# A change to a kernel

A Trainium2 kernel in raw Bass. Each change is traced through the code before it is run; then its result is given, and at the end why.

## The inputs

From the reference program:

~~~python
D_MODEL = 1024
BATCH = 1
SEQ = 512
DEPTH = 1
DEC_BATCH = 1
DEC_SEQ = 1024
PAST_LEN = 128
D_RNN = 1280
N_LRU_BLOCKS = 8
LRU_BLOCK = D_RNN // N_LRU_BLOCKS
LRU_C = 8.0
LRU_CONV_W = 4
LRU_CONV_PAD = (2, 1)
HEAD_DIM = 128
N_HEADS = D_MODEL // HEAD_DIM
N_KV_HEADS = 2
GROUP = N_HEADS // N_KV_HEADS
WINDOW = 128
BLOCK = 128
N_BUCKETS = 32
MAX_DISTANCE = 128
Q_DIM = N_HEADS * HEAD_DIM
KV_DIM = N_KV_HEADS * HEAD_DIM
D_FF = 3 * D_MODEL
FFN_CONV_W = 3
FFN_CONV_PAD = (1, 1)
ALPHA = (2.0 * DEPTH) ** 0.25
BETA = (8.0 * DEPTH) ** -0.25
LN_EPS = 1e-5
NEG_INF = -1e30
SPLIT_SIZES = (D_RNN, D_RNN, Q_DIM, KV_DIM, KV_DIM, D_MODEL, D_MODEL)
SPLIT_IDX = tuple(sum(SPLIT_SIZES[:i + 1]) for i in range(len(SPLIT_SIZES) - 1))
D_IN = sum(SPLIT_SIZES)
V_OFF = 2 * D_RNN + Q_DIM + KV_DIM
kernel_name = "hybrid_rglru_swa_encoder"
~~~

The reference program's inputs, by name, type and shape:

~~~text
x_prompt: float32 [1, 512, 1024]
x_sample: float32 [1, 1024, 1024]
rel_table: float32 [32, 8]
w_in: float32 [1, 1024, 6144]
b_in: float32 [1, 6144]
w_lru_conv: float32 [1, 4, 1280]
b_lru_conv: float32 [1, 1280]
w_rg_a: float32 [1, 2, 8, 160, 160]
b_rg_a: float32 [1, 2, 8, 160]
w_rg_x: float32 [1, 2, 8, 160, 160]
b_rg_x: float32 [1, 2, 8, 160]
lru_lambda: float32 [1, 2, 1280]
w_lru_out: float32 [1, 1280, 1024]
attn_sink: float32 [1, 8]
w_attn_out: float32 [1, 1024, 1024]
w_o: float32 [1, 1024, 1024]
b_o: float32 [1, 1024]
ln1_g: float32 [1, 1024]
ln1_b: float32 [1, 1024]
w_up: float32 [1, 1024, 6144]
b_up: float32 [1, 6144]
w_ffn_conv: float32 [1, 3, 6144]
b_ffn_conv: float32 [1, 6144]
w_down: float32 [1, 3072, 1024]
b_down: float32 [1, 1024]
ln2_g: float32 [1, 1024]
ln2_b: float32 [1, 1024]
~~~

## The kernel

This version passes the check below. Parts that the changes do not touch are left out, as marked.

~~~python
import math
from contextlib import ExitStack, contextmanager
import numpy as np
import concourse.bass as bass
from concourse import mybir
F32 = mybir.dt.float32
F32R = mybir.dt.float32r
ALU = mybir.AluOpType
ACT = mybir.ActivationFunctionType
P = 128
D_MODEL = 1024
KD = D_MODEL // P
# ... lines 13 to 34 left out
SEQS = (1024, 512)
NAMES = ("x_sample", "x_prompt")
TMAX = max(SEQS)
# ... lines 38 to 82 left out
for _q in range(len(SEQS)):
# ... lines 84 to 89 left out
    USE.append(_use)
    TOTAL.append(_count)
def use(q, phase, n, g=0):
    return USE[q][phase, n] + (SLOT.count(SLOT[n]) * g if phase == "mlp" else 0)
def build(nc, A, out):
    ctx = ExitStack()
    with ctx:
        base = 16512
        spot = [base]
        def place(name, shape, dtype=F32, at=None):
            size = int(np.prod(shape[1:])) * 4
            if at is None:
                at = spot[0]
                spot[0] = at + (size + 127) // 128 * 128
                assert spot[0] <= 229344, (name, spot[0])
            return nc.alloc_sbuf_tensor_at(name, shape, dtype, offset=at)
        def part(start):
            spot[0] = start
# ... lines 108 to 113 left out
        at_gs = spot[0]
        gs_raw = place("gs_raw", [96, GATEW])
        gs = place("gs", [96, GATEW], F32R)
        at_x = spot[0]
        wide = [place(f"X{n}", [P, KD, TMAX], F32R) for n in "HL"]
        turn = spot[0]
        decay_p = small[:, 0:2 * RT]
        decay_n = small[:, 2 * RT:4 * RT]
        q_bias = small[:, 4 * RT:4 * RT + HEADS]
        sm = 4 * RT + HEADS
        lam_t = [small[:, 160 + 2 * RT * i:160 + 2 * RT * (i + 1)] for i in range(4)]
        part(at_x)
        narrow = [place(f"X{n}1", [P, KD, SEQS[1]], F32R) for n in "HL"]
        x_in1 = place("x_in1", [P, KD, SEQS[1]])
        part(at_x + 32 * 1024)
        narrow_yr = [place(f"YR{n}1", [P, RT - BLOCKS, SEQS[1]], F32R) for n in "HL"]
        part(at_x + 44 * 1024)
        lanes = [place(f"W{i}", [P, 2, SLAB], F32R) for i in (5, 6)]
        part(turn + 64 * 1024)
        x_in = [place("x_in", [P, KD, TMAX]), x_in1]
        X = [wide, narrow]
        part(turn)
        u_raw = place("u_raw", [P, TMAX + 4])
        u = [place(f"u{i}", [P, TMAX]) for i in range(2)]
        u_head = place("u_head", [P, TMAX], F32R)
        u_tail = place("u_tail", [P, TMAX], F32R)
        u_stack = place("u_stack", [96, TMAX], F32R)
        at_sig = spot[0]
        sig = [place(f"sig{i}", [P, TMAX]) for i in range(4)]
        tau = [[place(f"tau{n}{i}", [P, TMAX]) for i in range(2)] for n in range(2)]
        sq = place("sq", [P, TMAX])
        gelu_g = place("gelu_g", [P, TMAX])
        sig_rest = place("sig_rest", [P, TMAX])
        ur = place("ur", [P, TMAX])
        ur_head = place("ur_head", [P, TMAX], F32R)
        ur_tail = place("ur_tail", [P, TMAX], F32R)
        gelu_gr = place("gelu_gr", [P, TMAX])
        sigr = [place(f"sigr{i}", [P, TMAX]) for i in range(4)]
        part(at_sig)
        onehot = place("onehot", [33, RELW])
        rel_tab = place("rel_tab", [33, HEADS * P])
        rel_row = place("rel_row", [P, HEADS, RELW])
        part(turn)
        QH = place("QH", [P, GROUP, TMAX], F32R)
        QL = place("QL", [P, GROUP, TMAX], F32R)
        KH = place("KH", [P, TMAX], F32R)
        KL = place("KL", [P, TMAX], F32R)
        VH = place("VH", [P, TMAX // P, P], F32R)
        VL = place("VL", [P, TMAX // P, P], F32R)
        qkv = [place(f"qkv{i}", [P, TMAX]) for i in range(2)]
        bias = place("bias", [P, GROUP, BAND])
        probs = [place(f"probs{i}", [P, GROUP, BAND]) for i in range(2)]
        PTH = place("PTH", [P, 3, CH], F32R)
        PTL = place("PTL", [P, 3, CH], F32R)
        AOH = [place(f"AOH{i}", [P, CH], F32R) for i in range(2)]
        AOL = [place(f"AOL{i}", [P, CH], F32R) for i in range(2)]
        mix_out = [place(f"mix_out{i}", [P, TMAX]) for i in range(2)]
        part(turn)
        AT = [[place(f"AT{n}", [P, KD, TMAX], F32R) for n in "HL"]]
        YR = [[place(f"YR{n}", [P, RT - BLOCKS, TMAX], F32R) for n in "HL"], narrow_yr]
        gate_in = [[place(f"gate_in{i}", [P, TMAX]) for i in range(2)]]
        z_out = [[place(f"z_out{i}", [P, TMAX]) for i in range(2)]]
        z_in = [[place(f"z_in{i}", [P, TMAX]) for i in range(2)]]
# ... lines 177 to 184 stand in the diff
        at_h = spot[0]
        HH = place("HH", [P, FG, TMAX], F32R)
        HL = place("HL", [P, FG, TMAX], F32R)
        at_v = spot[0]
        v_raw = place("v_raw", [P, TMAX + 2])
        g_raw = place("g_raw", [P, TMAX + 2])
        v_conv = place("v_conv", [P, TMAX])
        g_conv = place("g_conv", [P, TMAX])
        squares = g_conv
        eps = small[:, 112:113]
        for i in range(2, 5):
            W.append(place(f"W{i}", [P, 2, D_MODEL], F32R))
        W += lanes
        part(at_v)
        g2 = place("g2", [P, D_MODEL])
        part(at_v + 2 * TMAX * 4)
        b2 = place("b2", [P, D_MODEL])
        part(at_h + 3 * TMAX * 4)
        g1_row = place("g1_row", [P, D_MODEL])
        part(at_h + (FG + 2) * TMAX * 4)
        down_row = place("down_row", [P, D_MODEL])
        b1_row = place("b1_row", [P, D_MODEL])
        for k in range(6):
            part(turn + 64 * 1024 + k * 8192 if k < 2 else at_h + (k - 2) * 8192)
            wo[0].append(place(f"wo{k}", [P, 2, D_MODEL], F32R))
        slabs = [W + z for z in wo]
        def half(q, slot, t):
            return slabs[q][slot][:, t, :]
        bo_row = acc[:, TMAX // P - 1, :]
        part(at_w)
        x_tok = [place(f"x_tok{i}", [P, SLAB])[:, 0:D_MODEL] for i in range(4)]
        part(at_gs)
        x1 = [place(f"x1{i}", [P, CH]) for i in range(2)]
        ps = ctx.enter_context(nc.psum_tensor("ps", [P, 8, CH], F32))
        def scratch(name, shape, dtype=F32):
            return nc.dram_tensor(name, shape, dtype).ap()
        w_split = scratch("w_split", (SLABS_SEQ, P, 2, SLAB))
        gs_dram = scratch("gs_dram", (BLOCKS, 96, GATEW))
        rel_dram = nc.dram_tensor("rel_dram", (HEADS, P, RELW), F32).ap()
        gate_dram = [scratch(f"gate_dram{q}", (16, P, T)) for q, T in enumerate(SEQS)]
        yh_dram = [scratch(f"yh_dram{q}", (RT, P, T)) for q, T in enumerate(SEQS)]
# ... lines 226 to 232 stand in the diff
            every = []
            def __init__(self, name):
                self.sem = sem(name)
                PerSeq.every.append(self.sem)
            def __getitem__(self, q):
                return self.sem
        def of_each(name):
            return [sem(f"{name}_{q}") for q in range(len(SEQS))]
        raw_in = [sem(f"raw_in{i}") for i in range(2)]
        stack_in = sem("stack_in")
        split_begun = sem("split_begun")
        w_saved = [sem(f"w_saved{i}") for i in range(5)]
        wo_saved = sem("wo_saved")
        gs_saved = sem("gs_saved")
        w_landed = [sem(f"w_landed{i}") for i in range(13)]
        split_done = sem("split_done")
        pool_step = sem("pool_step")
        slab_done = sem("slab_done")
        consts_in = sem("consts_in")
        consts_ready = sem("consts_ready")
        rel_mm = sem("rel_mm")
        rel_evac = sem("rel_evac")
        rel_stored = sem("rel_stored")
        exp_lam = sem("exp_lam")
        dve_step = sem("dve_step")
        act_step = sem("act_step")
        phase_end = sem("phase_end")
        x_landed = [sem(f"x_landed{i}") for i in range(KD // 2)]
        x_head_done = sem("x_head_done")
        x_split = sem("x_split")
        cleared = sem("cleared")
        pads_clear = of_each("pads_clear")
        proj_evac = of_each("proj_evac")
        gate_full = of_each("gate_full")
        gate_evac = of_each("gate_evac")
        raw_read = of_each("raw_read")
        u_split = of_each("u_split")
        stack_moved = of_each("stack_moved")
        rest_moved = of_each("rest_moved")
        conv_begun = of_each("conv_begun")
        input_gated = of_each("input_gated")
        decay_done = of_each("decay_done")
        q_ready = of_each("q_ready")
        root_done = of_each("root_done")
        scan_done = of_each("scan_done")
        y_ready = of_each("y_ready")
        y_stored = of_each("y_stored")
        mix_taken = PerSeq("mix_taken")
        mix_stored = [PerSeq(f"mix_stored{i}") for i in range(2)]
        qkv_evac = PerSeq("qkv_evac")
        qkv_split = PerSeq("qkv_split")
        bias_in = PerSeq("bias_in")
        v_turned = PerSeq("v_turned")
        v_split = PerSeq("v_split")
        scores_full = PerSeq("scores_full")
        scores_out = PerSeq("scores_out")
        shift_ready = PerSeq("shift_ready")
        exp_done = PerSeq("exp_done")
        probs_ready = PerSeq("probs_ready")
# ... lines 292 to 302 left out
        z_stored = [PerSeq(f"z_stored{i}") for i in range(2)]
        z_loaded = [PerSeq(f"z_loaded{i}") for i in range(2)]
        prod_taken = PerSeq("prod_taken")
# ... lines 306 to 350 left out
        def end_phase(eng, number, wait=True):
# ... lines 352 to 375 left out
        slab_at = {e: i for i, e in enumerate(order_lru)}
        proj_at = {e: i for i, e in enumerate([e for e in order_lru if e[0] != "gates"])}
        channel_at = {e[1:]: i for i, e in enumerate([e for e in order_lru if e[0] == "u"])}
        def feature_tile(h, jj):
            return BLOCKS + h if jj == REST_TILE else HALF * h + jj
        def behind_gates(h, jj):
            at = slab_at[("gates", h, jj)] + 1
            out = []
            while at < len(order_lru) and order_lru[at][0] != "gates":
                out.append(order_lru[at])
# ... lines 386 to 388 left out
        def out_before(q):
            return sum(T // P // 2 for T in SEQS[:q])
# ... lines 391 to 396 left out
        def stack_rests(eng, q, T, h, jj):
            eng.wait_ge(u_split[q], channel_at[(h, REST_TILE)] + 1)
            rows = slice(REST * jj, REST * (jj + 1))
            for n, src in enumerate((ur_head, ur_tail, ur_head)):
# ... lines 401 to 415 left out
        with nc.Block() as block:
            @block.sync
            def _(sp):
# ... lines 419 to 435 left out
                T = SEQS[0]
                width_of = [GATEW if e[0] == "gates" else D_MODEL for e in order_lru]
                for n, (kind, h, jj) in enumerate(order_lru):
# ... lines 439 to 483 left out
                T = SEQS[1]
                mlp_end = first_slab(0, "mlp") + 12 * (NG - 1) + 3
                last_gates = None
                for n, (kind, h, jj) in enumerate(order_lru):
# ... lines 488 to 526 left out
            def _(pool):
                order = Order(pool, pool_step)
                pool.sem_inc(split_done, 2)
                def split(s, slot, landed, width, saves):
# ... lines 531 to 535 left out
                    order(pool.tensor_scalar(half(0, slot, 0)[:, 0:width], raw[slot][:, 0:width], 1.0, 1.0, ALU.mult, ALU.mult))
                    return pool.tensor_tensor(half(0, slot, 1)[:, 0:width], raw[slot][:, 0:width],
                                              half(0, slot, 0)[:, 0:width].bitcast(F32), ALU.subtract)
                def split_stack(landed):
# ... lines 540 to 543 left out
                    order(pool.tensor_scalar(gs[:, :], gs_raw[:, :], 1.0, 1.0, ALU.mult, ALU.mult))
# ... lines 545 to 547 left out
                if True:
                    q, T = 0, SEQS[0]
                    s0 = first_slab(q, "lru")
                    gate = 0
                    for n, (kind, h, jj) in enumerate(order_lru):
# ... lines 553 to 568 left out
                    for k in range(KD):
# ... lines 570 to 577 left out
                        order(pool.tensor_scalar(head, raw[k % 2][:, 0:D_MODEL], 1.0, 1.0, ALU.mult, ALU.mult))
# ... lines 579 to 581 left out
                    def split_mlp(s, n, landed, free, saves):
# ... lines 583 to 588 left out
                        order(pool.tensor_scalar(half(0, slot, 0)[:, 0:D_MODEL], raw[n % 2][:, 0:D_MODEL], 1.0, 1.0, ALU.mult, ALU.mult))
# ... lines 590 to 606 left out
                q, T = 1, SEQS[1]
# ... lines 608 to 617 left out
            def _(pe):
# ... lines 619 to 621 left out
                def product(group, T, nk, lhs, rhs, ready=None):
                    last = None
                    for k in range(nk):
                        if ready:
                            ready(k)
                        for n, (wl, xl) in enumerate(((0, 0), (0, 1), (1, 0))):
# ... lines 628 to 643 left out
                for q, T in enumerate(SEQS):
# ... lines 645 to 655 left out
                    def gates(h, jj):
# ... lines 657 to 663 left out
                        for m in range(5):
# ... lines 665 to 668 left out
                            for i, (wl, xl) in enumerate(((0, 0), (0, 1), (1, 0))):
# ... lines 670 to 696 left out
                    for kv in range(KV):
# ... lines 698 to 725 left out
                        def scores(n, heads):
                            lo, hi = max(0, n - 1), min(nb, n + 2)
                            blk = kv * nb + n
                            for hd in heads:
# ... lines 730 to 734 left out
                                for i, (a, b) in enumerate(((QH, KH), (QH, KL), (QL, KH))):
# ... lines 736 to 738 left out
                        def mixture_gates(n, side):
# ... lines 740 to 747 left out
                            for k in range(KD):
                                for i, (wl, xl) in enumerate(((0, 0), (0, 1), (1, 0))):
# ... lines 750 to 770 left out
                        def mix_values(n):
# ... lines 772 to 776 left out
                            for i in range(hi - lo):
                                pe.wait_ge(pt_split[q], before + i + 1)
                                for j, (a, b) in enumerate(((VH, PTH), (VH, PTL), (VL, PTH))):
# ... lines 780 to 796 left out
                    for m in range(KD):
                        pe.wait_ge(prod_taken[q], m + 1)
# ... lines 799 to 803 left out
                    for m in range(KD):
                        pe.wait_ge(prod_taken[q], KD + m + 1)
# ... lines 806 to 811 left out
                    def mixed_out(tt, k):
                        pair = pair_of(tt)
                        for n, (wl, xl) in enumerate(((0, 0), (0, 1), (1, 0))):
# ... lines 815 to 827 left out
                    for k in range(KD):
                        slab_in(q, "w_o", k)
                        pe.wait_ge(mix_split[q], k + 3)
                        for tt in range(nt // 2):
                            if k == 0 and tt >= 2:
                                pe.wait_ge(prod_taken[q], 2 * KD + tt - 1)
# ... lines 834 to 836 left out
                    for tt in range(nt // 2, nt):
                        if tt >= 4:
                            pe.wait_ge(res_taken[q], tt - 3)
                        else:
                            pe.wait_ge(prod_taken[q], 2 * KD + tt - 1)
# ... lines 842 to 859 left out
                    def up_half(n, side):
# ... lines 861 to 864 left out
                        for k in range(KD):
# ... lines 866 to 870 left out
                            for i, (wl, xl) in enumerate(((0, 0), (0, 1), (1, 0))):
# ... lines 872 to 875 left out
                    def down_part(g, tt, kk):
# ... lines 877 to 879 left out
                        for n, (wl, xl) in enumerate(((0, 0), (0, 1), (1, 0))):
# ... lines 881 to 925 left out
                    if q + 1 < len(SEQS):
                        q += 1
                        for n in range(AHEAD):
                            pe.wait_ge(down_added[q - 1], nt * NG + n)
                            project(n, SEQS[q], "lru", n,
# ... lines 931 to 934 left out
            def _(act):
                order = Order(act, act_step)
                A1 = nc.scalar.activation
                def psum(group, T):
                    return ps[:, 2 * group:2 * group + T // CH, :].rearrange("p a b -> p (a b)")
# ... lines 940 to 942 left out
                def load_x(q):
                    for i in range(KD // 2):
                        act.dma_start(x_in[q][:, 2 * i:2 * i + 2, 0:SEQS[q]],
                                      A[f"xT{q}"][2 * i:2 * i + 2, :, :].rearrange("k p t -> p k t")).then_inc(x_landed[i], 16)
                def head_of_x(q, k):
                    act.wait_ge(x_landed[k // 2], 16 * (q + 1))
                    A1(X[q][0][:, k, 0:SEQS[q]], x_in[q][:, k, 0:SEQS[q]], ACT.Copy).then_inc(x_head_done, 1)
# ... lines 950 to 953 left out
                for q, T in enumerate(SEQS):
# ... lines 955 to 969 left out
                    def take_projection(e, dst, func, b):
                        n = proj_at[e]
                        act.wait_ge(slab_done, s0 + slab_at[e] + 3)
                        A1(dst, psum(n % 2, T), func, bias=b).then_inc(proj_evac[q], 1)
# ... lines 974 to 1073 left out
                    for kv in range(KV):
# ... lines 1075 to 1078 left out
                        for n in range(6):
# ... lines 1080 to 1086 left out
                            src = psum(QKV_GROUP[kv][n], T)
# ... lines 1088 to 1093 left out
                        mix_gate(LEAD_AT[kv], s0 + KV_AT[kv] + 6, psum(2, T))
# ... lines 1095 to 1104 left out
                            A1(stat[:, 12:16], stat[:, 16:20], ACT.Exp).then_inc(exp_done[q], 1)
                        def fills(n):
                            return [MIX_AT[kv] + f for f in range(n * per_block, min(FILLS[kv], (n + 1) * per_block))]
                        def heads_of(n):
                            lo, hi = max(0, n - 1), min(nb, n + 2)
                            blk = kv * nb + n
                            before = kv * pt_before(nb, nb) + pt_before(n, nb)
                            if blk:
                                act.wait_ge(attn_full[q], blk)
                            for i in range(hi - lo):
                                act.wait_ge(probs_turned[q], before + i + 1)
                                A1(PTH[:, i, :], ps[:, 4 + i, :], ACT.Copy).then_inc(pt_head[q], 1)
                            for m in fills(n):
                                half = (m - MIX_AT[kv]) % per_block
                                mix_gate(m, s0 + FILL_AT[kv] + m - MIX_AT[kv],
                                         psum(1, T) if per_block == 1 else ps[:, 2 + half, :])
                            act.wait_ge(attn_full[q], blk + 1)
                            if blk >= 2:
                                act.wait_ge(ao_stored[blk % 2][q], 32 * (blk // 2))
                            A1(AOH[blk % 2][:, :], ps[:, 7, :], ACT.Copy).then_inc(ao_head[q], 1)
                        def store(n):
                            blk = kv * nb + n
                            act.wait_ge(ao_split[q], blk + 1)
                            for dst, src in ((ah_dram[q], AOH), (al_dram[q], AOL)):
                                act.dma_start(dst[GROUP * kv:GROUP * (kv + 1), :, n * P:(n + 1) * P].rearrange("h p t -> p h t"),
                                              src[blk % 2][:, :].bitcast(F32).rearrange("p (h t) -> p h t", h=GROUP)).then_inc(ao_stored[blk % 2][q], 16)
                        exps(0)
                        for n in range(nb):
                            if n + 1 < nb:
                                exps(n + 1)
                            heads_of(n)
                            for m in fills(n):
                                store_mix_gate(m)
                            if n:
                                store(n - 1)
                            if kv == KV - 1 and fills(n) and not fills(n + 1):
                                for i in range(BLOCKS // 2):
                                    for dst, src in zip(X[q], (yh_dram, yl_dram)):
                                        for k in (2 * i, 2 * i + 1):
                                            act.dma_start(dst[:, k, 0:T].bitcast(F32), src[q][k, :, :]).then_inc(y_in[i][q], 16)
                        store(nb - 1)
                    for k in range(2):
                        act.wait_ge(ao_stored[k][q], 32 * nb)
                        act.wait_ge(mix_stored[k][q], 16 * 8)
                    act.wait_ge(act_step, order.count)
                    end_phase(act, end_of(q, "attn"))
                    for dst, src in zip(YR[q], (yh_dram, yl_dram)):
                        act.dma_start(dst[:, :, 0:T].bitcast(F32), src[q][BLOCKS:RT, :, :].rearrange("k p t -> p k t")).then_inc(y_in[4][q], 16)
                    def load_gate(i):
                        act.dma_start(gate_in[q][i % 2][:, 0:T], gate_dram[q][i, :, :]).then_inc(gate_loaded[i % 2][q], 16)
                    load_gate(0)
                    load_gate(1)
                    def load_attention(i):
                        for dst, src in zip(AT[q], (ah_dram, al_dram)):
                            act.dma_start(dst[:, 2 * i:2 * i + 2, 0:T].bitcast(F32),
                                          src[q][2 * i:2 * i + 2, :, :].rearrange("k p t -> p k t")).then_inc(at_in[q], 16)
                    def sigmoid(i):
                        act.wait_ge(gate_loaded[i % 2][q], 16 * (i // 2 + 1))
                        A1(gate_in[q][i % 2][:, 0:T], gate_in[q][i % 2][:, 0:T], ACT.Sigmoid).then_inc(gate_ready[q], 1)
                    sigmoid(0)
# ... lines 1165 to 1171 stand in the diff
                    for m in range(KD):
# ... lines 1173 to 1180 stand in the diff
                    nt = T // P
                    TH = T // 2
                    def load_x_tok(tt):
                        act.dma_start(x_tok[tt % 4], A[f"x{q}"][tt * P:(tt + 1) * P, :]).then_inc(x_tok_in[tt % 4][q], 16)
                    for tt in range(4):
                        if tt % 2 == 0:
                            act.wait_ge(slab_done, s0 + 1 + tt // 2)
                            if q == 0:
                                act.wait_ge(w_saved[tt // 2], 16 * use(q, "y_attn", KD - 2 + tt // 2))
                        load_x_tok(tt)
                    act.dma_start(bo_row, A["b_o"].partition_broadcast(P)).then_inc(bo_in[q], 16)
                    def normalise_token_tile(tt):
                        stat = ln_stat(tt % 4)
                        act.wait_ge(norm_ready[q], tt + 1)
                        A1(acc[:, tt, :], acc[:, tt, :], ACT.Identity, scale=stat[:, 3:4],
                           bias=stat[:, 4:5]).then_inc(normed[q], 1)
                    def take_back(half):
                        for k in range(KD):
                            g = half * KD + k
                            act.wait_ge(back[q], g + 1)
                            if g >= 2:
                                act.wait_ge(x1_split[q], g - 1)
                            A1(x1[g % 2][:, 0:TH], ps[:, 4 + 2 * half + k % 2, 0:TH], ACT.Identity, scale=col("ln1_g", k),
                               bias=col("ln1_b", k)).then_inc(x1_made[q], 1)
                    for tt in range(nt):
                        if tt == nt - 1:
                            take_back(0)
                        act.wait_ge(var_ready[q], tt + 1)
                        if tt + 4 < nt:
                            load_x_tok(tt + 4)
                        A1(ln_stat(tt % 4)[:, 2:3], ln_stat(tt % 4)[:, 1:2], ACT.Sqrt).then_inc(std_ready[q], 1)
                        normalise_token_tile(tt)
                    if q == 0:
                        act.wait_ge(wo_saved, 16 * 6)
                    for dst, name in ((g1_row, "ln1_g"), (b1_row, "ln1_b"), (down_row, "b_down")):
                        act.dma_start(dst[:, :], A[name].partition_broadcast(P)).then_inc(rows_in[q], 16)
                    take_back(1)
                    s0 = first_slab(q, "mlp")
                    act.wait_ge(pads_clear[q], 6)
                    with act.Fori(0, NG) as g:
                        for n in range(FG):
                            for k, dst in enumerate((v_raw, g_raw)):
                                act.wait_ge(slab_done, s0 + 12 * g + 2 * n + k + 3)
                                act.wait_ge(conv_done[q], 2 * FG * g + 2 * n + k + 1)
                                A1(dst[:, 1:T + 1], psum(k, T), ACT.Identity,
                                   bias=col("b_up", FT * k + FG * g + n)).then_inc(up_evac[q], 1)
                            act.wait_ge(conv_done[q], 2 * FG * g + 2 * n + 4)
                            A1(g_conv[:, 0:T], g_conv[:, 0:T], ACT.Gelu_apprx_tanh).then_inc(gelu_done[q], 1)
                    act.dma_start(g2[:, :], A["ln2_g"].partition_broadcast(P)).then_inc(affine_in[q], 16)
                    if q + 1 < len(SEQS):
                        load_x(q + 1)
                    act.wait_ge(h_split[q], FG * NG)
                    act.dma_start(b2[:, :], A["ln2_b"].partition_broadcast(P)).then_inc(affine_in[q], 16)
                    if q + 1 < len(SEQS):
                        for k in range(KD):
                            head_of_x(q + 1, k)
                    def store_out(tt):
                        act.wait_ge(out_ready[q], tt + 1)
                        act.dma_start(out[q][tt * P:(tt + 1) * P, :], raw[tt % 2][:, 0:D_MODEL]).then_inc(out_stored[tt % 2], 16)
# ... lines 1240 to 1247 left out
                    if q + 1 == len(SEQS):
# ... lines 1249 to 1255 left out
            def _(dve):
                order = Order(dve, dve_step)
                V = nc.vector
                def psum(group, T):
                    return ps[:, 2 * group:2 * group + T // CH, :].rearrange("p a b -> p (a b)")
                def tell(ins, s, value):
                    ins.then_inc(s, 1)
                    dve.wait_ge(s, value)
                def log_sigmoid_of_lambda():
                    lam = cols[:, COLS["lam"]:COLS["lam"] + 2 * RT]
                    t0, e, s, s2 = lam_t
                    order(V.tensor_scalar(t0, lam, -1.0, None, ALU.mult))
                    tell(V.tensor_tensor(t0, t0, lam, ALU.max), consts_ready, 1)
                    dve.wait_ge(exp_lam, 1)
                    order(V.tensor_scalar(s, e, 2.0, None, ALU.add))
                    order(V.reciprocal(s, s))
                    order(V.tensor_tensor(s, s, e, ALU.mult))
                    order(V.tensor_tensor(s2, s, s, ALU.mult))
                    terms = 9
                    order(V.tensor_scalar(t0, s2, 1.0 / (2 * terms + 1), None, ALU.mult))
                    for k in range(terms - 1, 0, -1):
                        order(V.scalar_tensor_tensor(out=t0, in0=t0, scalar=1.0 / (2 * k + 1), in1=s2, op0=ALU.add, op1=ALU.mult))
                    order(V.scalar_tensor_tensor(out=t0, in0=t0, scalar=1.0, in1=s, op0=ALU.add, op1=ALU.mult))
                    order(V.tensor_scalar(t0, t0, -2.0, None, ALU.mult))
                    order(V.scalar_tensor_tensor(out=t0, in0=lam, scalar=0.0, in1=t0, op0=ALU.min, op1=ALU.add))
                    order(V.tensor_scalar(decay_p, t0, 8.0, None, ALU.mult))
                    order(V.tensor_scalar(decay_n, t0, -8.0, None, ALU.mult))
                def tail_of_x(q, k):
                    dve.wait_ge(x_head_done, KD * q + k + 1)
                    tell(V.tensor_tensor(X[q][1][:, k, 0:SEQS[q]], x_in[q][:, k, 0:SEQS[q]], X[q][0][:, k, 0:SEQS[q]].bitcast(F32),
                                         ALU.subtract), x_split, KD * q + k + 1)
                for q, T in enumerate(SEQS):
                    for s, n in ((scan_done, 2), (y_ready, 1)):
                        dve.sem_inc(s[q], n)
                    if q == 0:
# ... lines 1291 to 1293 left out
                        order(V.tensor_scalar(q_bias, cols[:, COLS["b_qkv"]:COLS["b_qkv"] + HEADS], SCALE, None, ALU.mult))
# ... lines 1295 to 1297 left out
                    tell(V.memset(u_raw[:, 0:2], 0.0), pads_clear[q], 1)
                    tell(V.memset(u_raw[:, T + 2:T + 4], 0.0), pads_clear[q], 2)
                    def convolve(h, jj):
# ... lines 1301 to 1303 left out
                        for k in range(1, 4):
                            ins = V.scalar_tensor_tensor(out=dst[:, 0:T], in0=u_raw[:, k:k + T], scalar=col("conv_w", RT * k + tile),
                                                         in1=dst[:, 0:T], op0=ALU.mult, op1=ALU.add)
                            if k < 3:
                                order(ins)
                            else:
                                tell(ins, raw_read[q], number + 1)
                    def split_channels(h, jj):
                        src, head, tail = (ur, ur_head, ur_tail) if jj == REST_TILE else (u[jj % 2], u_head, u_tail)
                        order(V.tensor_copy(head[:, 0:T], src[:, 0:T]))
                        tell(V.tensor_tensor(tail[:, 0:T], src[:, 0:T], head[:, 0:T].bitcast(F32), ALU.subtract),
                             u_split[q], channel_at[(h, jj)] + 1)
                    def decay_steps(h, jj, r, i, chan):
                        n = 5 * h + jj
                        order(V.tensor_tensor(i[0], i[0], chan[:, 0:T], ALU.mult))
                        tell(V.tensor_tensor(i[1], i[1], chan[:, 0:T], ALU.mult), input_gated[q], n + 1)
                        for d in range(2):
                            dve.wait_ge(decay_done[q], 6 * n + 5 + d)
                            tau_d = tau[n % 2][d][:, 0:T]
                            tell(V.scalar_tensor_tensor(out=tau_d, in0=square(d, T), scalar=1.0, in1=tau_d, op0=ALU.add, op1=ALU.mult),
                                 q_ready[q], 2 * n + d + 1)
                    def recur(h, jj, r, i, gate):
                        n = 5 * h + jj
                        tau_j = [t[:, 0:T] for t in tau[n % 2]]
                        for d in range(2):
                            dve.wait_ge(root_done[q], 2 * n + d + 1)
                            order(V.tensor_tensor(i[d], i[d], tau_j[d], ALU.mult))
                            o, a, b = (z if d == 0 else z[:, ::-1] for z in (tau_j[d], r[d], i[d]))
                            tell(V.tensor_tensor_scan(o, a, b, 0.0, ALU.mult, ALU.add), scan_done[q], 2 * n + d + 3)
                        order(V.tensor_tensor(tau_j[0], tau_j[0], tau_j[1], ALU.add))
                        dve.wait_ge(proj_evac[q], proj_at[("g", h, jj)] + 3)
                        order(V.tensor_tensor(tau_j[0], tau_j[0], gate, ALU.mult))
                        dve.wait_ge(y_stored[q], 32 * (n + 1))
                        order(V.tensor_copy(tau_j[1].bitcast(F32R), tau_j[0]))
                        tell(V.tensor_tensor(tau_j[0].bitcast(F32R), tau_j[0], tau_j[1], ALU.subtract),
# ... lines 1339 to 1369 left out
                    for s, n in ((prod_taken, 2), (mix_split, 2), (conv_done, 2), (down_added, 1)):
                        dve.sem_inc(s[q], n)
                    nb = T // P
                    for kv in range(KV):
                        def split_values():
# ... lines 1375 to 1378 left out
                            tell(V.tensor_tensor(vl, vps, vh.bitcast(F32), ALU.subtract), v_split[q], kv + 1)
                        if kv == 0:
                            split_values()
                        for n in range(1, 6):
# ... lines 1383 to 1388 left out
                            tell(V.tensor_tensor(tl, qkv[g % 2][:, 0:T], hd.bitcast(F32), ALU.subtract),
                                 qkv_split[q], 5 * kv + n)
                            if kv and n == 1:
                                split_values()
                        dve.wait_ge(bias_in[q], 16 * (kv + 1))
                        def shift(n):
                            lo, hi = max(0, n - 1), min(nb, n + 2)
                            blk = kv * nb + n
                            w = (hi - lo) * P
                            off = P * (lo - (n - 1))
                            stat = small[:, sm + 24 * (blk % 2):sm + 24 * (blk % 2) + 24]
                            sink = cols[:, COLS["sink"] + GROUP * kv:COLS["sink"] + GROUP * (kv + 1)]
                            if blk >= 2:
                                dve.wait_ge(probs_turned[q], pt_count(blk - 1, nb))
                            for hd in range(GROUP):
                                dve.wait_ge(scores_full[q], GROUP * blk + hd + 1)
                                tell(V.tensor_tensor_reduce(out=probs[blk % 2][:, hd, 0:w], in0=ps[:, hd % 2, 0:w],
                                                            in1=bias[:, hd, off:off + w], scale=1.0, scalar=NEG,
                                                            op0=ALU.add, op1=ALU.max, accum_out=stat[:, hd:hd + 1]),
                                     scores_out[q], GROUP * blk + hd + 1)
                            order(V.tensor_tensor(stat[:, 0:4], stat[:, 0:4], sink, ALU.max))
                            order(V.tensor_tensor(stat[:, 16:20], sink, stat[:, 0:4], ALU.subtract))
                            tell(V.tensor_scalar(stat[:, 4:8], stat[:, 0:4], -1.0, None, ALU.mult), shift_ready[q], blk + 1)
                        def normalise(n):
                            lo, hi = max(0, n - 1), min(nb, n + 2)
                            blk = kv * nb + n
                            w = (hi - lo) * P
                            stat = small[:, sm + 24 * (blk % 2):sm + 24 * (blk % 2) + 24]
                            dve.wait_ge(exp_done[q], blk + 1)
                            order(V.tensor_tensor(stat[:, 8:12], stat[:, 8:12], stat[:, 12:16], ALU.add))
                            order(V.reciprocal(stat[:, 20:24], stat[:, 8:12]))
                            for hd in range(GROUP):
                                ins = V.tensor_scalar(probs[blk % 2][:, hd, 0:w], probs[blk % 2][:, hd, 0:w],
                                                      stat[:, 20 + hd:21 + hd], None, ALU.mult)
                                if hd < GROUP - 1:
                                    order(ins)
                                else:
                                    tell(ins, probs_ready[q], blk + 1)
                        def tails_of(n):
                            lo, hi = max(0, n - 1), min(nb, n + 2)
                            blk = kv * nb + n
                            before = kv * pt_before(nb, nb) + pt_before(n, nb)
                            for i in range(hi - lo):
                                dve.wait_ge(pt_head[q], before + i + 1)
                                tell(V.tensor_tensor(PTL[:, i, :], ps[:, 4 + i, :], PTH[:, i, :].bitcast(F32), ALU.subtract),
                                     pt_split[q], before + i + 1)
                            dve.wait_ge(ao_head[q], blk + 1)
                            if blk >= 2:
                                dve.wait_ge(ao_stored[blk % 2][q], 32 * (blk // 2))
                            tell(V.tensor_tensor(AOL[blk % 2][:, :], ps[:, 7, :], AOH[blk % 2][:, :].bitcast(F32), ALU.subtract),
                                 ao_split[q], blk + 1)
                        shift(0)
                        for n in range(nb):
                            normalise(n)
                            if n + 1 < nb:
                                shift(n + 1)
                            tails_of(n)
                    end_phase(dve, end_of(q, "attn"))
                    s0 = first_slab(q, "y_lru")
# ... lines 1448 to 1456 stand in the diff
                        mixed = gate_in[q][m % 2][:, 0:T]
# ... lines 1458 to 1465 stand in the diff
                    def statistics(src, stat, stats6, announce, value):
                        for half in range(2):
                            order(V.bn_stats(stats6[:, 6 * half:6 * half + 6], src[:, CH * half:CH * (half + 1)]))
                        order(V.bn_aggr(stat[:, 0:2], stats6))
                        tell(V.tensor_scalar(stat[:, 1:2], stat[:, 1:2], EPS, None, ALU.add), announce, value)
                    def scale_and_shift(stat, announce, value):
                        order(V.reciprocal(stat[:, 3:4], stat[:, 2:3]))
                        tell(V.scalar_tensor_tensor(out=stat[:, 4:5], in0=stat[:, 0:1], scalar=-1.0, in1=stat[:, 3:4],
                                                    op0=ALU.mult, op1=ALU.mult), announce, value)
                    stats6 = small[:, sm + 48:sm + 60]
                    s0 = first_slab(q, "w_o")
                    nt = T // P
                    TH = T // 2
                    def prepare(tt):
                        dve.wait_ge(x_tok_in[tt % 4][q], 16 * (tt // 4 + 1))
                        order(V.scalar_tensor_tensor(out=x_tok[tt % 4], in0=x_tok[tt % 4], scalar=ALPHA, in1=bo_row,
                                                     op0=ALU.mult, op1=ALU.add))
                    def add_residual(tt):
                        if tt < nt - 1:
                            dve.wait_ge(mixed_full[q], tt + 1)
                        else:
                            dve.wait_ge(slab_done, s0 + KD + 2)
                        pair = (tt + 2) % 4
                        tell(V.tensor_tensor(acc[:, tt, :], x_tok[tt % 4],
                                             ps[:, 2 * pair:2 * pair + 2, :].rearrange("p a b -> p (a b)"), ALU.add),
                             res_taken[q], tt + 1)
                        if tt >= 4:
                            dve.wait_ge(normed[q], tt - 3)
                        statistics(acc[:, tt, :], ln_stat(tt % 4), stats6, var_ready[q], tt + 1)
                        dve.wait_ge(std_ready[q], tt + 1)
                        scale_and_shift(ln_stat(tt % 4), norm_ready[q], tt + 1)
                    def split_back(half):
                        at = slice(half * TH, (half + 1) * TH)
                        for k in range(KD):
                            g = half * KD + k
                            dve.wait_ge(x1_made[q], g + 1)
                            order(V.tensor_copy(X[q][0][:, k, at], x1[g % 2][:, 0:TH]))
                            tell(V.tensor_tensor(X[q][1][:, k, at], x1[g % 2][:, 0:TH], X[q][0][:, k, at].bitcast(F32), ALU.subtract),
                                 x1_split[q], g + 1)
                    dve.wait_ge(bo_in[q], 16)
                    for tt in range(4):
                        prepare(tt)
                    for tt in range(nt):
                        if tt >= nt // 2 and tt + 2 < nt and nt > 4:
                            for t in (2 * (tt - nt // 2) + 4, 2 * (tt - nt // 2) + 5):
                                prepare(t)
                        if tt == nt - 1:
                            split_back(0)
                        add_residual(tt)
                    split_back(1)
                    s0 = first_slab(q, "mlp")
                    n_clear = 2
                    if q == 0:
                        dve.wait_ge(wo_saved, 16 * 6)
                    for buf in (v_raw, g_raw):
                        for at in (0, T + 1):
                            n_clear += 1
                            tell(V.memset(buf[:, at:at + 1], 0.0), pads_clear[q], n_clear)
                    def pair(g, n):
                        for k, (src, dst) in enumerate(((v_raw, v_conv), (g_raw, g_conv))):
                            tile = FT * k + FG * g + n
                            dve.wait_ge(up_evac[q], 2 * FG * g + 2 * n + k + 3)
                            order(V.tensor_scalar(dst[:, 0:T], src[:, 0:T], col("fconv_w", tile), col("fconv_b", tile),
                                                  ALU.mult, ALU.add))
                            order(V.scalar_tensor_tensor(out=dst[:, 0:T], in0=src[:, 1:T + 1], scalar=col("fconv_w", 2 * FT + tile),
                                                         in1=dst[:, 0:T], op0=ALU.mult, op1=ALU.add))
                            tell(V.scalar_tensor_tensor(out=dst[:, 0:T], in0=src[:, 2:T + 2], scalar=col("fconv_w", 4 * FT + tile),
                                                        in1=dst[:, 0:T], op0=ALU.mult, op1=ALU.add),
                                 conv_done[q], 2 * FG * g + 2 * n + k + 3)
                        dve.wait_ge(gelu_done[q], FG * g + n + 1)
                        order(V.tensor_tensor(v_conv[:, 0:T], v_conv[:, 0:T], g_conv[:, 0:T], ALU.mult))
# ... lines 1537 to 1539 left out
                        tell(V.tensor_tensor(HL[:, n, 0:T], v_conv[:, 0:T], HH[:, n, 0:T].bitcast(F32), ALU.subtract),
# ... lines 1541 to 1546 left out
                    def add_down(g, tt):
                        bank = 2 * ((tt + 2) % 4)
                        wait_down(g, tt)
                        tell(V.tensor_tensor(acc[:, tt, :], ps[:, bank:bank + 2, :].rearrange("p a b -> p (a b)"), acc[:, tt, :], ALU.add),
                             down_added[q], nt * g + tt + 2)
                    def start_sum(tt):
                        order(V.scalar_tensor_tensor(out=acc[:, tt, :], in0=acc[:, tt, :], scalar=ALPHA, in1=g1_row[:, :],
                                                     op0=ALU.mult, op1=ALU.mult))
                        order(V.tensor_tensor(acc[:, tt, :], acc[:, tt, :], down_row[:, :], ALU.add))
                    pair(0, 0)
                    dve.wait_ge(rows_in[q], 48)
                    order(V.scalar_tensor_tensor(out=down_row[:, :], in0=b1_row[:, :], scalar=ALPHA, in1=down_row[:, :],
                                                 op0=ALU.mult, op1=ALU.add))
# ... lines 1560 to 1576 left out
                    for tt in range(nt):
# ... lines 1578 to 1581 left out
                        tell(V.tensor_tensor_reduce(out=acc[:, tt, :], in0=ps[:, bank:bank + 2, :].rearrange("p a b -> p (a b)"),
                                                    in1=acc[:, tt, :], scale=1.0, scalar=0.0, op0=ALU.add, op1=ALU.add,
                                                    accum_out=stat[:, 0:1]), down_added[q], nt * (NG - 1) + tt + 2)
                        tell(V.tensor_scalar(stat[:, 1:2], stat[:, 0:1], -1.0 / D_MODEL, None, ALU.mult), mean2[q], tt + 1)
                        dve.wait_ge(out_stored[tt % 2], 16 * (out_before(q) + tt // 2))
                        order(V.scalar_tensor_tensor(out=row, in0=acc[:, tt, :], scalar=stat[:, 1:2], in1=g2[:, :], op0=ALU.add, op1=ALU.mult))
                        dve.wait_ge(std2[q], tt + 1)
                        order(V.reciprocal(stat[:, 3:4], stat[:, 2:3]))
                        tell(V.scalar_tensor_tensor(out=row, in0=row, scalar=stat[:, 3:4], in1=b2[:, :], op0=ALU.mult, op1=ALU.add),
# ... lines 1591 to 1606 left out
def kernel(**inputs):
# ... lines 1608 to 1660 left out
    for q, name in enumerate(NAMES):
# ... lines 1662 to 1666 left out
    outs = [nc.dram_tensor(f"y{q}", (T, D_MODEL), F32, kind="ExternalOutput").ap() for q, T in enumerate(SEQS)]
    build(nc, aps, outs)
    r = run_bass_kernel_spmd(nc, [arrays], core_ids=[0])
    y = {name: r.results[0][f"y{q}"].reshape(1, T, D_MODEL) for q, (name, T) in enumerate(zip(NAMES, SEQS))}
    return y["x_prompt"], y["x_sample"]
~~~

## The check

Each version is built for the chip and then run in the instruction-level simulator with its race detector on. The run must end, and the outputs must be finite and agree with the reference within bounds. A version can fail by a data race, a semaphore race, a deadlock, NaN or inf, wrong values, a read of memory that it has not written, or a refusal by the build. The simulator fills memory that was never written with NaN and refuses most reads of bytes that still belong to an earlier tile. The race detector takes semaphore waits and drains, with what follows from them, as order. Queue order serves between TensorE's matmuls and transposes, except in the row-tile case below; on another engine it does not order a compute instruction's write after an earlier compute instruction's read, whatever the distance. It also counts as data races, when nothing orders them, two engines on one PSUM bank and 32-partition quadrant, reads included; two matmuls from different row tiles of one tiling mode into one bank and quadrant; and two Pool instructions in which different Q7 cores both read or both write the same 16 partitions, the cores being counted from each operand's start partition. A wait on an engine's compute instruction covers its earlier compute instructions. Most reads of SBUF or PSUM bytes last written under another tensor's name are refused, padding included.

## Change 1, to the kernel above

~~~diff
--- before.py
+++ after.py
@@ -177,8 +177,7 @@
         part(turn)
         AT.append([place(f"AT{n}1", [P, KD, SEQS[1]], F32R) for n in "HL"])
         gate_in.append([place(f"gate_in{i}1", [P, SEQS[1]]) for i in range(2)])
-        z_out.append([place(f"z_out{i}1", [P, SEQS[1]]) for i in range(2)])
-        z_in.append([place(f"z_in{i}1", [P, SEQS[1]]) for i in range(2)])
+        z_kept = [place(f"z_kept{m}", [P, SEQS[1]]) for m in range(KD)]
         wo = [[], [place(f"wo{k}1", [P, 2, D_MODEL], F32R) for k in range(6)]]
         part(turn)
         acc = place("acc", [P, TMAX // P, D_MODEL])
@@ -226,7 +225,7 @@
         yl_dram = [scratch(f"yl_dram{q}", (RT, P, T)) for q, T in enumerate(SEQS)]
         ah_dram = [scratch(f"ah_dram{q}", (HEADS, P, T)) for q, T in enumerate(SEQS)]
         al_dram = [scratch(f"al_dram{q}", (HEADS, P, T)) for q, T in enumerate(SEQS)]
-        z_dram = [scratch(f"z_dram{q}", (KD, P, T)) for q, T in enumerate(SEQS)]
+        z_dram = scratch("z_dram", (KD, P, SEQS[0]))
         def sem(name):
             return ctx.enter_context(nc.semaphore(name))
         class PerSeq:
@@ -1165,7 +1164,8 @@
                     for m in range(KD):
                         sigmoid(m + 1)
                         act.wait_ge(prod_taken[q], m + 3)
-                        act.dma_start(z_dram[q][m, :, :], z_out[q][m % 2][:, 0:T]).then_inc(z_stored[m % 2][q], 16)
+                        if q == 0:
+                            act.dma_start(z_dram[m, :, :], z_out[q][m % 2][:, 0:T]).then_inc(z_stored[m % 2][q], 16)
                         load_gate(m + 2)
                         if m < KD // 2:
                             load_attention(m)
@@ -1173,8 +1173,9 @@
                         if m >= 2:
                             act.wait_ge(mix_split[q], m - 2 + 3)
                             load_gate(KD + m)
-                        act.wait_ge(z_stored[m % 2][q], 16 * (m // 2 + 1))
-                        act.dma_start(z_in[q][m % 2][:, 0:T], z_dram[q][m, :, :]).then_inc(z_loaded[m % 2][q], 16)
+                        if q == 0:
+                            act.wait_ge(z_stored[m % 2][q], 16 * (m // 2 + 1))
+                            act.dma_start(z_in[q][m % 2][:, 0:T], z_dram[m, :, :]).then_inc(z_loaded[m % 2][q], 16)
                         if m:
                             sigmoid(KD + m)
                     s0 = first_slab(q, "w_o")
@@ -1448,9 +1449,10 @@
                     for m in range(KD):
                         dve.wait_ge(slab_done, s0 + m + 3)
                         dve.wait_ge(gate_ready[q], m + 1)
-                        if m >= 2:
+                        if q == 0 and m >= 2:
                             dve.wait_ge(z_stored[m % 2][q], 16 * (m // 2))
-                        tell(V.tensor_tensor(z_out[q][m % 2][:, 0:T], psum(m % 2, T), gate_in[q][m % 2][:, 0:T], ALU.mult),
+                        gated = z_kept[m] if q else z_out[q][m % 2]
+                        tell(V.tensor_tensor(gated[:, 0:T], psum(m % 2, T), gate_in[q][m % 2][:, 0:T], ALU.mult),
                              prod_taken[q], m + 3)
                     s0 = first_slab(q, "y_attn")
                     for m in range(KD):
@@ -1458,8 +1460,12 @@
                         dve.wait_ge(slab_done, s0 + m + 3)
                         dve.wait_ge(gate_ready[q], KD + m + 1)
                         tell(V.tensor_tensor(mixed, psum(m % 2, T), mixed, ALU.mult), prod_taken[q], KD + m + 3)
-                        dve.wait_ge(z_loaded[m % 2][q], 16 * (m // 2 + 1))
-                        order(V.tensor_tensor(mixed, mixed, z_in[q][m % 2][:, 0:T], ALU.add))
+                        if q == 0:
+                            dve.wait_ge(z_loaded[m % 2][q], 16 * (m // 2 + 1))
+                        else:
+                            dve.wait_ge(prod_taken[q], KD + m + 3)
+                        gated = z_kept[m] if q else z_in[q][m % 2]
+                        order(V.tensor_tensor(mixed, mixed, gated[:, 0:T], ALU.add))
                         order(V.tensor_copy(X[q][0][:, m, 0:T], mixed))
                         tell(V.tensor_tensor(X[q][1][:, m, 0:T], mixed, X[q][0][:, m, 0:T].bitcast(F32), ALU.subtract),
                              mix_split[q], m + 3)
~~~

### Trace

1. Hunks in order.
 - Layout at `part(turn)`: the q=1 `z_out`/`z_in` tiles go, eight `z_kept` tiles [128,512] come, and `wo{k}1` shifts.
 - `z_dram`: one tensor (8,128,1024).
 - ACT y_lru loop: the z store becomes q=0 only, with `z_stored`.
 - ACT y_attn loop: the `z_stored` wait and z load become q=0 only, with `z_loaded`.
 - DVE y_lru loop: the `z_stored` wait becomes q=0 only; the destination is `z_kept[m]` for q=1.
 - DVE y_attn loop: the `z_loaded` wait is replaced by a `prod_taken` wait for q=1; the source is `z_kept[m]`.

2. Space. For q=1 from `turn`: AT pair 2×16384 = 32 KiB, gate_in 2×2048 to 36 KiB, z_kept 8×2048 to 52 KiB, wo 6×8192 to 100 KiB (102400 bytes). Previously wo ran from 44 to 92 KiB. The u group from the same `turn` ends at 4224 + 24×4096 = 102528 bytes and already satisfies `assert spot[0] <= 229344`. No allocation failure follows.

3. Does `z_kept` (36 to 52 KiB) land on live attention bytes? QH and QL end at 32, KH 36, KL 40, VH 44, VL 48, qkv 56 KiB. So z_kept 0-1 lie on KL, 2-3 on VH, 4-5 on VL, 6-7 on qkv[0]. DVE writes them after `end_phase(dve, end_of(q, "attn"))` and after `dve.wait_ge(slab_done, s0 + m + 3)`, which needs a PE y_lru slab of this sequence. PE starts that slab after its attention matmuls, and a wait on an engine's compute instruction covers its earlier compute instructions, so PE reads of KL, VH and VL are behind it. The qkv tiles are read by DVE in subtracts that end in `tell`, itself a wait, and by PE turns that are also earlier. ACT's qkv writes come before the DVE reads they feed. That write is ordered.

4. y_lru on DVE, q=1, T=512. m=0 writes z_kept0, `prod_taken` reaches 3; m=3 writes z_kept3, value 6; m=7 writes z_kept7, value 10. Could dropping the `z_stored` wait matter? It protected a ring of two tiles from a DMA still reading. Eight distinct tiles have no reuse and q=1 no longer has that DMA. Each write is [128,512] from `psum(m % 2, T)`: T//CH = 1 bank, shape [128,512], matching `gated[:, 0:512]`. One PSUM input and two SBUF operands, all starting at partition 0, which VectorE may take.

5. gate_in reuse on ACT, q=1. At y_lru m, `act.wait_ge(prod_taken[q], m + 3)` precedes `load_gate(m + 2)` into gate_in[m%2]; the DVE read of that tile carried the value waited on. That wait stays outside the `if`. At m=7 it loads gate 9. In y_attn, m=2 waits `mix_split` ≥ 3, meaning iteration 0 finished, then loads gate 10 into tile 0; m=7 waits ≥ 8, iteration 5, and loads gate 15. None of this relied on the removed z DMA.

6. y_attn on DVE, q=1. m=0: product to `mixed`, `tell(... prod_taken[q], KD + m + 3)` waits for 11; the added wait for 11 repeats it. m=4 is 15, m=7 is 18; the initial 2 plus 16 increments equals 18, so no wait lacks its increment. The add reads z_kept[m], written by DVE earlier under the same name and confirmed by the `tell` at value m+3. Read after write on VectorE needs a semaphore according to the Trainium skill's VectorE page, and this one has it. No stale read or NaN.

7. q=0 path. `z_dram[m, :, :]` is [128,1024] and T=1024, so store and load shapes agree. Each load waits `z_stored[m % 2] >= 16*(m//2+1)`: m=0 16, m=7 64, with four stores per parity. Unchanged in values. For q=1, `z_stored` and `z_loaded` get no increment and the printed code has no wait left on them. A shared PerSeq semaphore that rests unused cannot satisfy a wrong wait here. Whether other lines name z_out[1] is not visible.

8. The moved wo tiles: what new bytes do they cover? New wo4 is 84 to 92, wo5 92 to 100 KiB. In attention layout AOH is 86-90, AOL 90-94, mix_out 94-102 KiB. Formerly wo ended in AOL0; now it includes AOL1 and most of mix_out. Are mix_out stores finished before SP loads? ACT does `act.wait_ge(ao_stored[k][q], 32 * nb)` and `act.wait_ge(mix_stored[k][q], 16 * 8)` before its `end_phase`. The old tiles already lay on AOH, so the loads already needed the attention end; a load gated on that phase end covers mix_out too. SP's own gate is left out.

9. The moved wo tiles against the later ring. acc is 0-32 KiB, HH 32-48, HL 48-64, v_raw/g_raw/v_conv/g_conv 64-80.25, then W2 80.25-88.25, W3 88.25-96.25, W4 96.25-104.25 KiB. Old wo met W2 and W3 (wo4 76-84, wo5 84-92) but not W4. New wo5 meets W4 in 96.25-100. Can SP fill W4 with an MLP slab while PE still reads wo5? That depends on the slot order and waits in lines left out. The former W2 overlap with wo4 and wo5 already demanded that W2 wait for the end of the w_o reads; if W2 precedes W4 on SP's queue, W4 inherits that wait. If W4 were filled first, or carried a w_o slab in q=1, a race would follow. The printed lines show neither.

10. Remaining overlaps. g1_row (44-48) now lies on z_kept4-5, down_row and b1_row (56-64) on wo. ACT issues those DMAs after `normalise_token_tile(nt-1)`, which follows `norm_ready` and thus `add_residual(3)` with `slab_done >= s0 + KD + 2`: all w_o slabs and all z_kept reads are past. Pads in v_raw and g_raw are set by DVE after the same wait. bo_row (28-32) lies on AT as before, independent of the shift. HH writes by DVE come still later.

11. Weighing. The dataflow through z_kept is ordered, counted and initialised. The riskiest new read is the add of `z_kept[m]`, closed by the `tell` on `prod_taken` in y_lru. The only open point is W4 against wo5, with mix_out against wo5 as a lesser one; a failure there would be a data race. The forecast is a pass, with a race as the alternative.

Verdict before the run: it passes the check (chance of passing: 68 in 100).

### Result

The version failed with a data race.

~~~text
RaceCondition: Single-core race (core 0)
READ(wo51_142) without proper synchronization with prior op WRITE(W4_152) that updates w_landed4 to 16, but this READ only waited on w_landed4 >= 0. The prior op is SDMA packets on HWDGE queue of SP (qSPDynamicHW) engines 0,1,2,3,4,5,6,7,8,9,10,11,12,13,14,15 (#508 on engine 0).
Prior Instruction I-1073 :  SP DMACopy wait:S[slab_done]>=227 out=[dt.float32@W4_152_set:[[2048, 128], [1024, 2], [1, 1024]]] in=[dt.float32@w_split_set+26214400:[[1280, 256], [1, 1], [1, 1024]]] queue=qSPDynamicHW mode=Copy oob_is_err=True cce_op=AluOpType.bypass single_packet=False ant_dge_precooked=False  update:S[w_landed4]+=16
Current Instruction I-11740 :  PE Matmult out=[dt.float32@ps_set+1024:[[4096, 128], [1, 512]]] in=[dt.float32r@wo51_142_set+1024:[[2048, 128], [1, 512]], dt.float32r@XH1_60_set+2944:[[4096, 128], [1, 128]]] start_tensor_calc=False stop_tensor_calc=False tile_size=(128, 128) tile_position=(0, 0) 
~~~

## Trying a fix

Step 9 names this overlap: `wo51_142`, moved to 92-100 KiB, meets `W4_152` at 96.25. PE's read (I-11740) has no order with SP's fill (I-1073, `slab_done` >= 227). The eight `z_kept` before `wo` push it; `wo` must return to 44 KiB, with four tiles placed elsewhere.

~~~diff
--- before.py
+++ after.py
@@ -178,6 +178,10 @@
         AT.append([place(f"AT{n}1", [P, KD, SEQS[1]], F32R) for n in "HL"])
         gate_in.append([place(f"gate_in{i}1", [P, SEQS[1]]) for i in range(2)])
-        z_kept = [place(f"z_kept{m}", [P, SEQS[1]]) for m in range(KD)]
+        z_kept = [place(f"z_kept{m}", [P, SEQS[1]]) for m in range(4)]
         wo = [[], [place(f"wo{k}1", [P, 2, D_MODEL], F32R) for k in range(6)]]
+        part(at_x + 40 * 1024)
+        z_kept += [place(f"z_kept{m}", [P, SEQS[1]]) for m in (4, 5)]
+        part(at_gs)
+        z_kept += [place(f"z_kept{m}", [P, SEQS[1]]) for m in (6, 7)]
         part(turn)
         acc = place("acc", [P, TMAX // P, D_MODEL])
~~~

Four tiles fill 36-44 KiB, so `wo` regains its passing 44-92 KiB. Two fill the gap between `narrow_yr` and `lanes`; two take the bytes of `x1`, idle after the gate matmuls until `take_back`. The `slab_done` waits should order earlier readers, and `var_ready` the later `x1` writes. The risk is a use of either place in a left-out line, likely small. Chance of passing: 88 in 100.

The patched version passed the check.

The run confirms that `wo` back at 44-92 KiB removes the race and that the four moved tiles raise no fault; the patched version was not run on a chip. The patch cures the fault, adds no wait and keeps all eight `z_kept` and the dropped DMAs. The forecast passes over `x_in1`, which also covers the bytes at `at_x + 40 * 1024`; its last printed readers come earlier. Calling both places idle partly guessed at left-out lines.

## Why change 1 failed

The rule, from the check and the message, is that unordered accesses to shared bytes race when one of them is a write. Before the change a gap of 4352 bytes, from 94208 to 98560, kept `wo5` and `W4` apart, so no wait between them was needed. On a chip the load is unordered with the read, so PE can multiply by the wrong weights (not run).

The trace in hindsight. Step 9 found the pair, computing the overlap as "96.25-100", and then let it go: "if W2 precedes W4 on SP's queue, W4 inherits that wait." That order was assumed, and the message shows that the fill of `W4` did not have that wait before it. It also wrote that a race would follow "If W4 were filled first", and passed on with "The printed lines show neither."

The printed layout pointed to it. `W2` and `W3` already overlapped the old `wo4` and `wo5`, so their MLP loads had to wait for those reads, while `W4` lay just beyond them. That made it a natural slot to fill ahead while the `wo` tiles were still being read. A newly shared range between two slots with separate `w_landed` semaphores should have lowered the forecast sharply.

The byte sums of steps 2, 3 and 8 hold. Step 8's lesser doubt, `mix_out` under `wo5`, is absent from the patched version, where `wo` ends at 94208 before `mix_out`.

To carry over. When a new tile shifts later hand-placed tiles, list each newly overlapping pair in bytes and require that their conflicting accesses be ordered; ask also which slots the next stage may load ahead while those tiles are still live.
